# A change to a kernel

A Trainium2 kernel in raw Bass. Each change is traced through the code before it is run; then its result is given, and at the end why.

## The inputs

From the reference program:

~~~python
D_MODEL = 1024
BATCH = 1
SEQ = 256
DEPTH = 1
DEC_BATCH = 8
DEC_SEQ = 4
PAST_LEN = 1024
PAGE_SIZE = 128
MLA_HEADS = 8
MLA_NOPE = 64
MLA_ROPE = 32
MLA_V = 64
Q_LORA = 384
KV_LORA = 256
MLA_SCALE = (MLA_NOPE + MLA_ROPE) ** -0.5
DSA_HEADS = 8
DSA_KV_HEADS = 2
DSA_HEAD_DIM = 64
DSA_SCALE = DSA_HEAD_DIM ** -0.5
IDX_HEADS = 8
IDX_DIM = 64
IDX_ROPE = 32
IDX_TOPK_MAX = 256
IDX_W_SCALE = (IDX_HEADS * IDX_DIM) ** -0.5
REL_BUCKETS = 32
REL_MAX_DIST = 128
PEER_HEADS = 8
PEER_NKEYS = 128
PEER_EXPERTS = PEER_NKEYS * PEER_NKEYS
PEER_QDIM = 256
PEER_HALF = PEER_QDIM // 2
PEER_TOPK = 16
PEER_CHUNK = 256
ROPE_THETA = 10000.0
NORM_EPS = 1e-6
Q_BLOCK = 128
SPLITS = (Q_LORA, KV_LORA, MLA_ROPE, DSA_HEADS * DSA_HEAD_DIM, DSA_KV_HEADS * DSA_HEAD_DIM,
          DSA_KV_HEADS * DSA_HEAD_DIM, IDX_HEADS * IDX_DIM, IDX_DIM, IDX_HEADS)
D_IN = sum(SPLITS)
MIX_WIDTH = MLA_HEADS * MLA_V + DSA_HEADS * DSA_HEAD_DIM
kernel_name = 'hybrid_mla_dsa_peer_step'
~~~

The reference program's inputs, by name, type and shape:

~~~text
x_prompt: float32 [1, 256, 1024]
x_sample: float32 [8, 4, 1024]
cache_ckv: float32 [1, 80, 128, 256]
cache_krope: float32 [1, 80, 128, 32]
cache_k: float32 [1, 80, 128, 2, 64]
cache_v: float32 [1, 80, 128, 2, 64]
cache_kidx: float32 [1, 80, 128, 64]
page_table: int32 [8, 8]
rel_bias: float32 [32, 8]
g_attn: float32 [1, 1024]
w_in: float32 [1, 1024, 2024]
g_q: float32 [1, 384]
w_uq: float32 [1, 384, 768]
g_kv: float32 [1, 256]
w_uk: float32 [1, 256, 8, 64]
w_uv: float32 [1, 256, 8, 64]
w_out: float32 [1, 1024, 1024]
g_ffn: float32 [1, 1024]
w_pq: float32 [1, 1024, 2048]
peer_keys: float32 [1, 8, 2, 128, 128]
peer_u: float32 [1, 16384, 1024]
peer_v: float32 [1, 16384, 1024]
g_final: float32 [1024]
~~~

## The kernel

This version passes the check below. Parts that the changes do not touch are left out, as marked.

~~~python
import math
from contextlib import ExitStack
import numpy as np
import concourse.bass as bass
from concourse import mybir
F32 = mybir.dt.float32
U32 = mybir.dt.uint32
I32 = mybir.dt.int32
ALU = mybir.AluOpType
ACT = mybir.ActivationFunctionType
AX = mybir.AxisListType
DM, SEQ, NB, NT, PAST, PAGE = 1024, 256, 8, 4, 1024, 128
NPG = PAST // PAGE
NH, NOPE, ROPE, VD = 8, 64, 32, 64
QL, KVL = 384, 256
KG, HD = 2, 64
HR = NH // KG
IDX = 64
QKD = IDX + ROPE
# ... lines 20 to 24 left out
REL_B = 32
KEYS, EXPERTS, PTOP = 128, 128 * 128, 16
P = [128, 128, NB * NT]
ROW0 = [0, 128, 256]
SPL = [QL, KVL, ROPE, NH * HD, KG * HD, KG * HD, NH * IDX, IDX, NH]
OFF = [sum(SPL[:i]) for i in range(len(SPL))]
O_CQ, O_CKV, O_KR, O_QB, O_KB, O_VB, O_QI, O_KI, O_WI = OFF
DIN = sum(SPL)
# ... lines 33 to 36 left out
TAKEN = -3e38
GU = 1156
# ... lines 39 to 45 stand in the diff
CW = 256
RU, RV, RD = 7, 9, 4
PAIR = 2
WIDE = 128 // PAIR
RC = 8 * PAIR
GELU_LAG, SUM_LAG, V_LAG = 3, 6, 5
# ... lines 52 to 54 left out
CHOOSE, EARLY = 2, 44
PRELOADED = 4
SLOTS = [128, 128, 32]
BASE = [sum(SLOTS[:t]) for t in range(3)]
FRONT = 5 * W_IN + 4 * W_HEADS + 8 * W_PQ + 16 * CHOOSE
# ... lines 60 to 65 stand in the diff
for n in range(sum(SLOTS)):
    places = [*range(RU), *(RU + i for i, (a, b) in enumerate(U_GUESTS) if a <= n <= b)]
    last = {p: max([m for m in range(n) if U_PLACE[m] == p], default=-1) for p in places}
    U_PLACE.append(min(places, key=lambda p: (last[p], p)))
# ... lines 70 to 81 left out
    V_PLACE[n], V_USE[n] = V_LAST[n] % RV, V_LAST[n] // RV + 1
STAIR = 16 + 15 * 8
# ... lines 84 to 89 stand in the diff
        def sb(name, shape, dt=F32):
            return ctx.enter_context(nc.sbuf_tensor(name, shape, dt))
        def sem(name):
            return ctx.enter_context(nc.semaphore(name))
        ident = sb("ident", [128, 128])
        ropet = sb("ropet", [128, 3, 64])
        wide_c = sb("wide_consts", [128, WIDE_C])
        tri, sel32, sel64 = wide_c[:, 0:256], wide_c[:, 256:288], wide_c[:, 288:288 + WIDE]
        iota16 = wide_c[:, 352:368]
        newmask, rowsum = (wide_c[:, at:at + GRP * 32].rearrange("p (g c) -> p g c", g=GRP) for at in (368, 432))
        first_u = sb("first_u", [128, DM])
        g_turned = sb("g_attn_turned", [128, 8])
# ... lines 102 to 108 stand in the diff
        rep_fan, eps = wide_c[0:64, 496:752], wide_c[:, 752:753]
        rep = rep_fan[0:32, :].rearrange("p (b c) -> p b c", b=NB)
        w_uq = sb("w_uq_sb", [128, 3, NH * QKD])
        uk_t = sb("uk_t", [128, HR, KVL])
# ... lines 113 to 120 left out
        eid = [sb(f"eid{t}", [128, SLOTS[t]], U32) for t in range(3)]
        gate = [sb(f"gate{t}", [128, SLOTS[t]]) for t in range(3)]
        ckv_nat = sb("ckv_nat", [128, 3, KVL])
# ... lines 124 to 127 left out
        small = sb("small", [128, 128 + NB * NPG])
# ... lines 129 to 145 left out
        mix_f = sb("mix_t", [128, 1024])
        xn2 = mix_f
        mix_t = [mix_f[:, 0:8 * P[t]].rearrange("p (k n) -> p k n", k=8) for t in range(3)]
        ql_f = sb("ql_t", [128, 2048])
# ... lines 150 to 153 left out
        cq_t = qn_t[:, 0:3, :]
        qp_t = [qb_t, qn_t]
        shared = sb("shared", [128, SHARED])
# ... lines 157 to 175 left out
        cqn = region("cqn", 128, QL)
# ... lines 177 to 211 left out
        sc = region("sc", 128, 4, KEYS)
        sv = region("sv", 128, 16, PTOP)
        si = region("si", 128, 16, PTOP)
        si_u = region("si_u", 128, 16, PTOP).bitcast(U32)
        cv = region("cv", 128, NH, PTOP)
        ci = region("ci", 128, NH, PTOP).bitcast(U32)
        ca = region("ca", 128, NH, PTOP).bitcast(U32)
        ea = region("ea", 128, NH * PTOP)
        eb = region("eb", 128, NH * PTOP)
        eu = region("eu", 128, NH * PTOP).bitcast(U32)
        gt = region("gt", 128, NH, PTOP)
        placed = si.bitcast(U32)
        pa, pb = ca, carve(shared, 2176, 128, NH, PTOP).bitcast(U32)
# ... lines 225 to 230 stand in the diff
        upper_keys = keys_t[:, 8:16, :].rearrange("p a b -> p (a b)")
        OUT_0 = [xr_odd[:, :], upper_keys, guest[:, 0:1024], guest[:, 1024:2048]]
# ... lines 233 to 235 left out
        zs = [z, z, bias_df[0:32, 0:DIN]]
        loose = [first_u[:, :], more_u[:, :], more_v[:, :], g_fin[:, :]]
        z2_kept = [f[:, :, :].rearrange("p a b -> p (a b)") for f in spread]
        junk = [z[:, 0:DM], shared[:, 0:DM], shared[0:32, 2 * DM:3 * DM]]
# ... lines 240 to 247 stand in the diff
        xr = [xr_even[:, :], xr_odd[:, :]]
        banks = [ctx.enter_context(nc.psum_tensor(f"bank{i}", [128, 512], F32)) for i in range(NRING)]
        bank_full = [sem(f"bank{i}_full") for i in range(NRING)]
        bank_free = [sem(f"bank{i}_free") for i in range(NRING)]
        turn = {}
        def take(pe, name):
            n = turn[name] = len(turn)
            if n >= NRING:
                pe.wait_ge(bank_free[n % NRING], n // NRING)
            return banks[n % NRING]
        def full(ins, name):
            ins.then_inc(bank_full[turn[name] % NRING], 1)
        def ready(eng, name):
            n = turn[name]
            eng.wait_ge(bank_full[n % NRING], n // NRING + 1)
            return banks[n % NRING]
        def drained(ins, name):
            ins.then_inc(bank_free[turn[name] % NRING], 1)
        def read_done(eng, name):
            n = turn[name]
            eng.wait_ge(bank_free[n % NRING], n // NRING + 1)
        class Signal:
            def __init__(self, name, steps, unit=1):
                self.sem, self.unit, self.sent = sem(name), unit, 0
                self.at = {k: i + 1 for i, k in enumerate(steps)}
            def send(self, ins, step):
                self.sent += 1
                assert self.at[step] == self.sent, (self.at, step)
                ins.then_inc(self.sem, self.unit)
# ... lines 277 to 290 stand in the diff
        small_w_in = sem("small_w_in")
        x_in = [sem(f"x{t}_in") for t in tiles]
        y_out = sem("y_stored")
        w_in_slot = [sem(f"w_slot{i}_in") for i in range(4)]
# ... lines 295 to 298 left out
        page_ids_in = sem("page_ids_in")
        idx_in = [sem(f"index_pages{b}_in") for b in range(2)]
        lat_in = [sem(f"latent_pages{i}_in") for i in range(3)]
        kv_in = [sem(f"kv_pages{i}_in") for i in range(4)]
        scr_d_out, scr_s_out, bias_in = sem("scratch_d_out"), sem("scratch_s_out"), sem("bias_in")
        bias_row_out = sem("bias_row_stored")
        stored_z = sem("stored_z")
        x_root_ready = Signal("x_root_ready", tiles)
        cq_ready = Signal("cq_ready", tiles)
# ... lines 308 to 318 left out
        queries_ready = sem("sample_queries_ready")
# ... lines 320 to 328 left out
        first_pair_scored = sem("first_two_heads_of_a_quad_scored")
        gate_sub = sem("gate_sub")
        gate_exp = sem("gate_exp")
        slots_ready = sem("slots_ready")
        chain_v, chain_a = sem("vector_chain"), sem("scalar_chain")
        links = {"v": 0, "a": 0}
        def link(eng, ins):
            k, s = {id(nc.vector): ("v", chain_v), id(nc.scalar): ("a", chain_a)}[id(eng)]
            links[k] += 1
            ins.then_inc(s, 1)
            eng.wait_ge(s, links[k])
        def place(n):
# ... lines 341 to 350 left out
        def lodged(eng, w, c):
            i = [k for k in range(4) if (w, c) in LODGED[k]][0]
            eng.wait_ge(lodge_in[i], 16 * (LODGED[i].index((w, c)) + 1))
            return lodge_view(lodge[i], w, c)
        u_in = [sem(f"u{i}_in") for i in range(RU + 2)]
        v_in = [sem(f"v{i}_in") for i in range(RV + len(V_END))]
        dots_done = sem("dots_done")
        spread_done, sums_done = sem("spread_weights_of_quads_done"), sem("sums_of_quads_done")
        bias_s_in = sem("sample_bias_in")
# ... lines 360 to 362 left out
        class Experts:
# ... lines 364 to 371 left out
            def advance(self, w):
                self.weight += w
                self.log.append((self.t, w))
                assert self.weight <= SHARES[self.t], (self.t, self.weight)
                first, end = FIRST_SLOT[self.t:self.t + 2]
                until = first + (end - first) * self.weight // SHARES[self.t] - self.lag
                while self.n < until:
                    self.slot(max(self.t - 1, 0), self.n)
                    self.n += 1
            def closer(self, lag):
                first, end = FIRST_SLOT[self.t:self.t + 2]
# ... lines 383 to 388 left out
        T = nc.tensor
        V = nc.vector
        A = nc.scalar
        def mm(o, l, r, start=True, stop=True):
            return T.matmul(o, lhsT=l, rhs=r, start=start, stop=stop, skip_group_check=True)
        def tr(o, i):
# ... lines 395 to 414 stand in the diff
                full(i, ("z", c, t))
            def next_tiles_z(c, first, end):
# ... lines 417 to 458 left out
            experts = Experts("PE", sum_slot, SUM_LAG)
# ... lines 460 to 785 left out
            def first_wo_product(c, first, end):
                b = banks[turn["wo", c, 0] % NRING] if first else take(pe, ("wo", c, 0))
                if c == 0:
                    pe.wait_ge(out_0_in, 16 * 4)
# ... lines 790 to 811 left out
            def first_query_product():
                pe.wait_ge(first_pq_in, 32)
                pe.wait_ge(keys_in, 16)
# ... lines 815 to 831 left out
            def query_product(c, t):
                n = P[t]
                b = take(pe, ("pq", c, t))
                for half in range(2 if t == 2 else 0):
                    w = chunk_wait((t, "pq", 2 * c + half))
# ... lines 837 to 841 left out
                for q in range(4 if t < 2 else 0):
                    if (c, t) == (1, 0):
                        pe.wait_ge(pq_1_in, 16 * 4)
                        w = [quarter(PQ_1, q // 2, k) for k in range(8)]
                    else:
                        w = lodged(pe, "pq", c)[:, q // 2, :, :] if t == 0 else chunk_wait((t, "pq", 2 * c + q // 2))
                        w = [w[:, k, :] for k in range(8)]
                    j = q % 2
                    for k in range(8):
                        i = mm(b[:, q * n:(q + 1) * n], w[k][:, j * 128:(j + 1) * 128], xt[t][:, k, 0:n], k == 0, k == 7)
# ... lines 852 to 857 stand in the diff
                read_done(pe, ("pq", c, t))
                if t == 2:
# ... lines 860 to 875 left out
                if (c, t) == (2, 0):
                    pe.wait_ge(keys_in, 32)
                b = take(pe, ("sc", c, t))
# ... lines 879 to 888 stand in the diff
                    cq_turn(0)
                z_product(0, c)
# ... lines 891 to 896 stand in the diff
            for t in tiles:
                experts.front(t)
                heads_part(t)
                if t < 2:
                    if t == 0:
                        pe.wait_ge(consts_in, CONSTS_IN)
# ... lines 903 to 922 left out
                for c in range(4):
# ... lines 924 to 929 left out
                        query_product(c, t)
# ... lines 931 to 937 stand in the diff
            experts.rest(2)
# ... lines 939 to 944 left out
        def _(act):
            def copy(name, o, i, last=True, scale=1.0):
# ... lines 947 to 957 stand in the diff
                z1_kept_done.send(A.activation(o, acc[:, 512 * (c % 2):512 * (c % 2) + ZC[c]], ACT.Copy, scale=x_root[1]), c)
# ... lines 959 to 979 left out
            experts = Experts("Activation", gelu_slot, GELU_LAG)
            share = experts.share
            def root(step, cols=slice(4, 5)):
                s = small[0:P[step[1]], cols]
                square_ready.wait(act, step)
                root_ready.send(A.activation(s, s, ACT.Sqrt), step)
            def y_root(t):
# ... lines 987 to 990 left out
                act.wait_ge(sums_done, (BASE[t] + SLOTS[t]) // PAIR)
# ... lines 992 to 1002 left out
            def split(a, m, n):
                return a.rearrange("p (a b) -> p a b", a=m)[:, :, 0:n]
# ... lines 1005 to 1009 left out
            def index_relus(t):
                for g in range(HG[t]):
# ... lines 1012 to 1014 left out
                    drained(A.activation(relu[g % 2][:, :], b[:, :], ACT.Relu), ("idx", t, g))
                    share(1)
# ... lines 1017 to 1023 stand in the diff
                    cq_evac(t)
# ... lines 1025 to 1128 left out
            def sample():
# ... lines 1130 to 1160 left out
                def folded(kind, g):
                    k = ready(act, (kind + "fold", g))
                    for c in range(2):
# ... lines 1164 to 1167 left out
                        else:
                            half = slice(c * 64, c * 64 + 64)
# ... lines 1170 to 1198 left out
            def gate_exps(t, p):
                h, m = PARTS[t][p]
                g = gt[:, h:h + m, :]
                act.wait_ge(gate_sub, CHOSEN[t] + p + 1)
# ... lines 1203 to 1218 left out
            for t in tiles:
                root(("x", t), slice(5 + t, 6 + t))
# ... lines 1221 to 1227 stand in the diff
                b = ready(act, ("z", c, 0))
                copy(("z", c, 0), z[:, c * 512:c * 512 + ZC[c]], b[:, 0:ZC[c]], scale=x_root[0])
# ... lines 1230 to 1234 left out
            for t in tiles:
# ... lines 1236 to 1247 left out
                if t == 0:
                    act.wait_ge(consts_in, CONSTS_IN)
# ... lines 1250 to 1299 left out
        def _(dve):
            def dot_slot(t, n):
# ... lines 1302 to 1304 left out
                V.tensor_tensor_reduce(out=u, in0=u, in1=xr[j], scale=1.0, scalar=0.0,
                                       op0=ALU.mult, op1=ALU.add, accum_out=dots[:, k:k + 1]).then_inc(dots_done, 1)
# ... lines 1307 to 1314 left out
            experts = Experts("DVE", dot_slot, 0)
# ... lines 1316 to 1322 left out
            def norm(src, gain, o, col):
                a = small[0:src.shape[0], col:col + 1]
                return V.scalar_tensor_tensor(out=o, in0=src, scalar=a, in1=gain, op0=ALU.mult, op1=ALU.mult)
            def rms(src, gain, o, step, sig, t):
                square_ready.send(mean_square(src, DM, 4, o), step)
                root_ready.wait(dve, step)
# ... lines 1329 to 1332 left out
            def rope(t, src, heads, stride, o, o_stride):
# ... lines 1334 to 1355 left out
            def copies(t):
                n, zt = P[t], zs[t]
# ... lines 1358 to 1362 left out
            def norms(t):
                n, zt = P[t], zs[t]
                z_q, z_kv = zt[0:n, O_CQ:O_CQ + QL], zt[0:n, O_CKV:O_CKV + KVL]
                mean_square(z_q, QL, 0, cqn[0:n, :])
# ... lines 1367 to 1374 stand in the diff
                if t == 0:
# ... lines 1376 to 1378 left out
                else:
# ... lines 1380 to 1385 stand in the diff
                post_ready.send(copies(t) if t else i, t)
                link(V, rope(t, zt[0:n, O_QI:O_QI + 1], NH, IDX, qq[0:n, 0, 0:1], QKD))
# ... lines 1388 to 1410 left out
            def prompt(t):
# ... lines 1412 to 1414 left out
                first = mask
                for g in range(HG[t]):
                    read_done(dve, ("idx", t, g))
                    for j in range(hp):
# ... lines 1419 to 1421 left out
                        first = iscore[:, 0:nk]
# ... lines 1423 to 1428 left out
                def best(r):
                    src = iwork[:, 0:nk] if r else iscore[:, 0:nk]
                    link(V, V.max(small[:, 24:32], src))
                    link(V, V.match_replace(out=iwork[:, 0:nk], in_to_replace=small[:, 24:32], in_values=src,
                                            imm_value=TAKEN))
# ... lines 1434 to 1437 left out
                def add_mask(g):
# ... lines 1439 to 1442 left out
                    hs = slice(4 * g, 4 * g + 4)
                    link(V, V.tensor_tensor(bias_and_mask[:, hs, :], bias_d[:, hs, 128:256], free(iscore, (0, 4), (1, 128)), ALU.add))
                steps = [(k, g) for k in "md" for g in range(HG[t])]
                def logits(n, kind, g):
# ... lines 1447 to 1451 left out
                    if kind == "m":
                        add = free(mask, (0, hp), (1, nk))
# ... lines 1454 to 1516 left out
                    drained(V.tensor_scalar(relu_s[g], k[:, :], 0.0, wcol[:, g:g + 1], ALU.max, ALU.mult), ("is", b, g))
# ... lines 1518 to 1600 left out
            def top16(score, work, values, index, last=None):
# ... lines 1602 to 1608 left out
                if last:
                    drained(i, last)
# ... lines 1611 to 1619 left out
            def best_keys(t, h0, m, name):
                n, b = 128, ready(dve, name)
                top16([b[0:n, j * 128:(j + 1) * 128] for j in range(2 * m)], [sc[0:n, j, :] for j in range(2 * m)],
                      [sv[0:n, 2 * h0 + j, :] for j in range(2 * m)], [si_u[0:n, 2 * h0 + j, :] for j in range(2 * m)], name)
            def choose(t, p, pause):
                n, (h0, m) = 128, PARTS[t][p]
                hs = slice(h0, h0 + m)
                ks = slice(16 * h0, 16 * (h0 + m))
                pause()
                V.tensor_tensor(cand[:, 0:m, 0:16], free(sv[:, 2 * h0, 0:1], (32, m), (0, 16)),
                                free(sv[:, 2 * h0 + 1, 0:1], (32, m), (1, 16)), ALU.add)
                link(V, V.tensor_tensor(cand[:, 0:m, 16:STAIR].rearrange("p h (a b) -> p h a b", b=8),
                                        free(sv[:, 2 * h0, 1:2], (32, m), (1, 15), (0, 8)),
                                        free(sv[:, 2 * h0 + 1, 0:1], (32, m), (0, 15), (1, 8)), ALU.add))
                c_ = [cand[0:n, h, :] for h in range(m)]
                top16(c_, c_, [cv[0:n, h0 + h, :] for h in range(m)], [ci[0:n, h0 + h, :] for h in range(m)])
                pause()
                V.tensor_tensor(gt[0:n, hs, :], cv[0:n, hs, :], free(cv[0:n, h0, 0:1], (PTOP, m), (0, PTOP)),
                                ALU.subtract).then_inc(gate_sub, 1)
                for half, step in enumerate((1024.0, 128.0)):
                    V.scalar_tensor_tensor(out=free(placed[:, 2 * h0 + half, 0:1], (32, m), (1, 16)), in0=free(iota16[:, 0:1], (0, m), (1, 16)),
                                           scalar=step, in1=free(si_u[:, 2 * h0 + half, 0:1], (32, m), (1, 16)), op0=ALU.mult, op1=ALU.add)
                link(V, V.tensor_scalar(pa[:, hs, :], ci[:, hs, :], 0x1F8, 7, ALU.bitwise_and, ALU.logical_shift_left))
                V.scalar_tensor_tensor(out=pb[:, hs, :], in0=pa[:, hs, :], scalar=2048.0, in1=pa[:, hs, :],
                                       op0=ALU.is_ge, op1=ALU.mult)
                link(V, V.tensor_scalar(pa[:, hs, :], pa[:, hs, :], 1024.0, 0.0, ALU.subtract, ALU.max))
                link(V, V.scalar_tensor_tensor(out=pb[:, hs, :], in0=ci[:, hs, :], scalar=128.0, in1=pb[:, hs, :],
                                               op0=ALU.mult, op1=ALU.subtract))
                for half, (place, e) in enumerate(((pa, ea), (pb, eb))):
                    link(V, V.tensor_tensor(free(hot[:, 0, 0:1], (256, m), (16, PTOP), (1, 16)),
                                            free(place[:, h0, 0:1], (16, m), (1, PTOP), (0, 16)),
                                            free(placed[:, 2 * h0 + half, 0:1], (32, m), (0, PTOP), (1, 16)), ALU.bitwise_xor))
                    link(V, V.tensor_reduce(out=e[:, ks], in_=hot[:, 0:16 * m, :], axis=AX.X, op=ALU.min))
                    if half == 0:
                        pause()
                for j, q in SPREAD[t]:
# ... lines 1656 to 1661 stand in the diff
                gates = gt[:, :, :].rearrange("p h k -> p (h k)")
                for j, q in SPREAD[t]:
                    i = V.tensor_tensor(by_head(laid(t, p, j, q, gate[t]), m), by_head(picked(t, p, j, q, gates), m),
# ... lines 1665 to 1671 stand in the diff
            def picked(t, p, j, q, a):
                (h0, m), w, every = PARTS[t][p], PART[t], 128 // PART[t]
# ... lines 1674 to 1677 left out
            def x_turned(t):
                for c in range(2):
# ... lines 1680 to 1686 stand in the diff
                square_ready.send(mean_square(x_in_sb[t][0:n, :], DM, 5 + t, junk[t]), ("x", t))
                if t == 0:
# ... lines 1689 to 1691 left out
                if t == 2:
                    link(V, i)
                    for q in range(1, 4):
# ... lines 1695 to 1706 stand in the diff
                post(t)
                if t < 2:
                    if t == 0:
                        dve.wait_ge(consts_in, CONSTS_IN)
# ... lines 1711 to 1715 left out
                for c in (0, 1) if t else (1, 0):
# ... lines 1717 to 1722 left out
                    drained(i, ("wo", c, t))
# ... lines 1724 to 1726 left out
                if t == 0:
                    b = ready(dve, ("x2", 0, 0))
                    drained(V.tensor_tensor(xt[0][:, 0:4, :], b[:, :].rearrange("p (a b) -> p a b", a=4),
# ... lines 1730 to 1732 left out
                for c in range(4):
# ... lines 1734 to 1743 left out
                    elif c:
                        for i in range(2 if c == 1 else 0):
                            experts.advance(CHOOSE)
                        best_keys(t, 2 * c, 2, ("sc", c, t))
# ... lines 1748 to 1756 stand in the diff
                if t:
                    experts.rest(t - 1)
# ... lines 1759 to 1764 left out
            assert handovers["PE"] == handovers["Activation"] == handovers["DVE"]
            for t in (1, 2):
# ... lines 1767 to 1777 stand in the diff
                                ).then_inc(bias_in, 16)
            def fetch_v(n):
# ... lines 1780 to 1784 left out
                if n == END_X:
                    pool.wait_ge(sums_done, BASE[2] // PAIR + 1)
                elif n in V_END:
                    pool.wait_ge(dots_done, max(m for m in range(N_SLOTS) if U_PLACE[m] == V_END[n]) + 1)
                elif n >= RV:
                    pool.wait_ge(sums_done, V_LAST[n] // PAIR + 1)
# ... lines 1791 to 1793 left out
                ).then_inc(v_in[V_PLACE[n]], 16)
            for t in tiles:
# ... lines 1796 to 1802 stand in the diff
                        pool.wait_ge(sums_done, 1)
                    if n == U_GUESTS[1][0]:
                        pool.wait_ge(sums_done, BASE[1] // PAIR + 1)
                    if U_LAST[n] >= 0:
                        pool.wait_ge(dots_done, U_LAST[n] + 1)
                    nc.gpsimd.indirect_dma_start(
                        out=u_ring[U_PLACE[n]], out_offset=None, in_=inp["peer_u"],
                        in_offset=bass.IndirectOffsetOnAxis(ap=eid[t][:, j:j + 1], axis=0)).then_inc(u_in[U_PLACE[n]], 16)
# ... lines 1811 to 1815 left out
        def _(sp):
            def load(o, i, s):
                sp.dma_start(o, i).then_inc(s, 16)
# ... lines 1819 to 1836 stand in the diff
                else:
                    load(lodge[i].rearrange("p (h c) -> p h c", h=2),
# ... lines 1839 to 1858 left out
            def store_rows(t):
                n, zt = P[t], zs[t]
# ... lines 1861 to 1891 left out
            def output(t):
                y_ready.wait(sp, t)
                if t < 2:
# ... lines 1895 to 1910 stand in the diff
                load(o, i, consts_in)
# ... lines 1912 to 1954 left out
            sp.dma_start(zs[2], scr_z2).then_inc(z_in, 16)
# ... lines 1956 to 1966 left out
            for h in range(NH):
                sp.dma_start(bias_s[h * NT:(h + 1) * NT, 0:PAST + NT],
                             bass.AP(scr_s.tensor, h * NT * WS + NT - 1, [[WS - 1, NT], [1, PAST + NT]])).then_inc(bias_s_in, 16)
# ... lines 1970 to 1998 left out
def shape_constants():
    f = np.float32
    pos = np.concatenate([np.arange(SEQ), np.tile(PAST + np.arange(NT), NB)]).astype(f)
# ... lines 2002 to 2011 stand in the diff
    ht = np.arange(32) % NT
# ... lines 2013 to 2022 left out
    rope = np.zeros((3 * 128, 64), f)
    rope[0:288] = np.concatenate([cos, cos, -sin, sin], 1)
    tri = np.where(col <= np.arange(128)[:, None], 0, NEG)
    c = {
        "ident": np.eye(128),
        "rope": rope.reshape(3, 128, 64).transpose(1, 0, 2),
        "wide": np.concatenate([tri, sel, np.tile(np.arange(16), (128, 1)), newmask.reshape(128, -1), rowsum.reshape(128, -1),
# ... lines 2030 to 2036 stand in the diff
    a = {k: np.asarray(v) for k, v in inputs.items()}
    def columns(w):
        return w.reshape(8, 128, -1, CW).transpose(2, 1, 0, 3).reshape(-1, 128, 8 * CW)
    w_in = a["w_in"][0].reshape(8, 128, DIN)
    a["w_in"] = np.concatenate([w_in[:, :, 512 * c:512 * c + n].transpose(1, 0, 2).reshape(128, -1) for c, n in enumerate(ZC)], 1)
    half = NH * VD
    mixed = a["w_out"][0, half:].reshape(KG, HR, HD, DM).transpose(1, 0, 2, 3).reshape(half, DM)
    a["g_attn"] = a["g_attn"][0].reshape(8, 128).T
    a["g_ffn_turned"] = a["g_ffn"][0].reshape(8, 128).T
# ... lines 2046 to 2051 stand in the diff
    a["peer_keys"] = a["peer_keys"][0].transpose(3, 0, 1, 2).reshape(128, 2 * NH, KEYS)
    pool = a["cache_k"].shape[1]
# ... lines 2054 to 2068 left out
def kernel(**inputs):
# ... lines 2070 to 2072 left out
    arrays, inp, cst, out = {}, {}, {}, {}
    laid = laid_out(inputs)
    for name in INPUTS:
        a = np.ascontiguousarray(laid[name])
        arrays[f"in_{name}"] = a
        inp[name] = nc.dram_tensor(f"in_{name}", a.shape, mybir.dt.from_np(a.dtype), kind="ExternalInput").ap()
    inp["peer_u"], inp["peer_v"] = (inp[n].rearrange("l e d -> (l e) d") for n in ("peer_u", "peer_v"))
    for name, a in shape_constants().items():
        arrays[f"const_{name}"] = a
        cst[name] = nc.dram_tensor(f"const_{name}", a.shape, F32, kind="ExternalInput").ap()
    for name, shape in OUTPUTS.items():
        out[name] = nc.dram_tensor(f"out_{name}", shape, F32, kind="ExternalOutput").ap()
    scr_b = nc.dram_tensor("bias_rows", (NH, GU), F32, kind="Internal").ap()
# ... lines 2086 to 2091 left out
~~~

## The check

Each version is built for the chip and then run in the instruction-level simulator with its race detector on. The run must end, and the outputs must be finite and agree with the reference within bounds. A version can fail by a data race, a semaphore race, a deadlock, NaN or inf, wrong values, a read of memory that it has not written, or a refusal by the build. The simulator fills memory that was never written with NaN and refuses most reads of bytes that still belong to an earlier tile.

## Change 1, to the kernel above

~~~diff
--- before.py
+++ after.py
@@ -39,7 +39,7 @@
 WIDE_C, SHORT_C = 753, 33
 WD = 383
 WS = 1031
-FIRST_IN, HOT_IN, NORM_IN, POST_IN, CONSTS_IN = 16 * 2, 16 * 2, 16 * 3, 16 * 2, 16 * 5
+POST_IN, CONSTS_IN = 16 * 3, 16 * 5
 NRING = 4
 SHARED = 4800
 NW = 2
@@ -60,6 +60,8 @@
 SHARES = [18 * CHOOSE, FRONT + 12 + 9 * W_PROMPT, FRONT - 8 * CHOOSE + 3 * W_INDEX + 2 * STEPS * sum(W_MID.values())]
 PARTS = [[(0, 1), (1, 1), (2, 2), (4, 2), (6, 2)], [(2 * c, 2) for c in range(4)], [(0, 1), (1, 1)]]
 STARTS = [[16 * h for h, _ in p] for p in PARTS]
+STARTS[0].insert(1, 8)
+GIVEN = [sum(len(p) for p in STARTS[:t]) for t in range(3)]
 CHOSEN = [sum(len(p) for p in PARTS[:t]) for t in range(3)]
 U_GUESTS = [(24, 118), (144, sum(SLOTS) - 1)]
 U_PLACE, U_LAST, U_USE = [], [], []
@@ -84,6 +86,18 @@
 FIRST_SLOT = [0, EARLY, 128, 256]
 def free(ap, *dims):
     return bass.AP(ap.tensor, ap.offset, [list(ap.ap[0])] + [list(d) for d in dims])
+def bucket_runs():
+    dist = np.maximum(PAST + NT - 1 - np.arange(GU), 0)
+    nf = np.maximum(dist, 1).astype(np.float32)
+    large = 16 + (np.log(nf / np.float32(16)) / np.float32(math.log(8.0)) * np.float32(16)).astype(np.int32)
+    bucket = np.where(dist < 16, dist, np.minimum(large, REL_B - 1))
+    runs = []
+    for j, b in enumerate(bucket.tolist()):
+        if runs and runs[-1][0] == b:
+            runs[-1][2] += 1
+        else:
+            runs.append([b, j, 1])
+    return runs
 def build(nc, inp, cst, out, scr_b, scr_d, scr_s, scr_z2):
     ctx = ExitStack()
     with ctx:
@@ -102,7 +116,7 @@
         g_ffn_turned = sb("g_ffn_turned", [128, 8])
         g_ffn = sb("g_ffn_sb", [128, DM])
         g_fin = sb("g_fin_sb", [128, DM])
-        g_q = sb("g_q_sb", [128, QL])
+        g_q = sb("g_q_sb", [128, 3])
         g_kv = sb("g_kv_sb", [128, KVL])
         short_c = sb("short_consts", [32, SHORT_C])
         newmask_i, ones = short_c[:, 0:32], short_c[:, 32:33]
@@ -225,6 +239,7 @@
         q_pre = [shared[:, 2304 + 128 * i:2432 + 128 * i] for i in range(2)]
         cand = ql_f[:, 0:2 * STAIR].rearrange("p (h c) -> p h c", h=2)
         hot = ql_f[:, 512:1024].rearrange("p (s c) -> p s c", c=16).bitcast(U32)
+        first_cand, first_hot = shared[:, 2304:2304 + STAIR], shared[:, 2440:2696].bitcast(U32)
         lodge = [rows_f[:, 0:4096], rows_f[:, 4096:8192], rows_f[:, 8192:12288], wflat[:, :]]
         LODGED = [[("in", 0)], [("in", 1)], [("in", 2)], [("in", 3), ("pq", 2), ("pq", 3)]]
         guest = shared[:, SHARED - 2048:SHARED]
@@ -240,8 +255,7 @@
         x_root = [small[0:128, 5 + t:6 + t] for t in range(3)]
         x_in_sb = [x[0], x[1], shared[0:32, DM:2 * DM]]
         xt_in = [xt[0], rows_f[:, 12288:13312].rearrange("p (k n) -> p k n", k=8), xt_2[:, :].rearrange("p (k n) -> p k n", k=8)]
-        hot_u = ql_f[0:32, 0:GU]
-        relb = small[0:32, 120:128]
+        rel_t = mix_f[0:NH, 0:REL_B]
         bias_row = bias_df[0:NH, 0:GU]
         acc = ctx.enter_context(nc.psum_tensor("acc", [128, DM], F32))
         xr_even = ctx.enter_context(nc.psum_tensor("xr_even", [128, DM], F32))
@@ -277,14 +291,15 @@
             def wait(self, eng, step):
                 eng.wait_ge(self.sem, self.at[step] * self.unit)
         tiles = [0, 1, 2]
-        first_in = sem("first_consts_in")
-        w_in_half = sem("first_half_of_w_in_0_in")
+        ident_in, first_in, rel_in = sem("ident_in"), sem("g_attn_in"), sem("rel_bias_in")
+        w_in_quarter, w_in_half = sem("first_quarter_of_w_in_0_in"), sem("second_quarter_of_w_in_0_in")
+        w_uq_in, bias_row_ready = sem("w_uq_in"), sem("bias_row_ready")
         consts_in = sem("consts_in")
         z1_done = Signal("z_columns_of_tile_1_multiplied", range(4))
         z1_kept_done = Signal("z_columns_of_tile_1_evacuated", range(4))
-        hot_in, post_in, keys_in = sem("hot_in"), sem("post_consts_in"), sem("keys_in")
+        post_in, keys_in = sem("post_consts_in"), sem("keys_in")
         lodge_in = [sem(f"lodge{i}_in") for i in range(4)]
-        norm_in, out_0_in, pq_1_in = sem("norm_consts_in"), sem("first_half_of_w_out_in"), sem("second_block_of_w_pq_in")
+        g_q_in, out_0_in, pq_1_in = sem("g_q_in"), sem("first_half_of_w_out_in"), sem("second_block_of_w_pq_in")
         first_pq_in = sem("first_pq_in")
         loose_in, g_fin_in = sem("second_half_of_w_out_in"), sem("g_fin_in")
         z2_out, z_in = sem("z2_stored"), sem("z_loaded")
@@ -395,20 +410,16 @@
             return T.transpose(o, i, ident[0:i.shape[0], 0:i.shape[0]])
         @block.tensor
         def _(pe):
-            def bias_rows():
-                pe.wait_ge(hot_in, HOT_IN)
-                for c in range(3):
-                    w = min(512, GU - 512 * c)
-                    b = take(pe, ("bias", c))
-                    full(mm(b[0:NH, 0:w], relb, hot_u[:, c * 512:c * 512 + w]), ("bias", c))
             def z_product(t, c):
                 if c == 0:
-                    pe.wait_ge(w_in_half, 16)
+                    pe.wait_ge(w_in_quarter, 16)
                     w = lodge_view(lodge[0], "in", 0)
                 else:
                     w = lodged(pe, "in", c)
                 b = take(pe, ("z", c, t))
                 for k in range(8):
+                    if (c, k) == (0, 2):
+                        pe.wait_ge(w_in_half, 16)
                     if (c, k) == (0, 4):
                         lodged(pe, "in", 0)
                     i = mm(b[0:P[t], 0:ZC[c]], xt_in[t][:, k, :], w[:, k, 0:ZC[c]], k == 0, k == 7)
@@ -852,6 +863,8 @@
                     if t and q == 1:
                         w_even_used.send(i, (t, "pq", 2 * c))
                         share(W_PQ)
+                    if (c, t) == (1, 0) and q < 2:
+                        experts.advance(CHOOSE)
                 full(i, ("pq", c, t))
                 if t:
                     share(W_PQ)
@@ -879,10 +892,9 @@
                 for j in range(4):
                     i = mm(b[0:n, j * 128:(j + 1) * 128], qp_t[c % 2][:, j, 0:n], keys_t[:, 4 * c + j, :])
                 full(i, ("sc", c, t))
-            pe.wait_ge(first_in, FIRST_IN)
+            pe.wait_ge(ident_in, 16)
             pe.wait_ge(x_in[0], 16)
             transpose_x(0, "x")
-            bias_rows()
             read_done(pe, ("x", 0, 1))
             for c in range(4):
                 if c == 3:
@@ -891,6 +903,7 @@
                 if c in (1, 2):
                     pe.wait_ge(x_in[c], 16)
                     transpose_x(c, "x")
+            pe.wait_ge(w_uq_in, 16)
             pe.wait_ge(post_in, POST_IN)
             read_done(pe, ("x", 1, 1))
             read_done(pe, ("x", 2, 1))
@@ -931,7 +944,7 @@
                     if t == 1 or t == 2 and c % 2:
                         for i in range(4):
                             share(CHOOSE)
-                    for i in range((6, 2, 4, 6)[c] if t == 0 else 0):
+                    for i in range((4, 2, 4, 6)[c] if t == 0 else 0):
                         experts.advance(CHOOSE)
                 if t:
                     experts.rest(t - 1)
@@ -947,11 +960,6 @@
                 c = A.activation(o, i, ACT.Copy, scale=scale)
                 if last:
                     drained(c, name)
-            def bias_rows():
-                for c in range(3):
-                    w = min(512, GU - 512 * c)
-                    b = ready(act, ("bias", c))
-                    copy(("bias", c), bias_row[:, c * 512:c * 512 + w], b[0:NH, 0:w])
             def keep_z1(c):
                 z1_done.wait(act, c)
                 o = z[:, c * 512:c * 512 + ZC[c]]
@@ -1017,7 +1025,10 @@
             def cq_evac(t):
                 n = P[t]
                 b = ready(act, ("cq", t))
-                copy(("cq", t), cq_t[:, :, 0:n], split(b[:, 0:3 * n], 3, n))
+                if t == 0:
+                    act.wait_ge(g_q_in, 16)
+                for j in range(3):
+                    copy(("cq", t), cq_t[:, j, 0:n], b[:, j * n:(j + 1) * n], j == 2, g_q[:, j:j + 1])
             def heads_part(t):
                 n, r0 = P[t], ROW0[t]
                 if t:
@@ -1221,7 +1232,6 @@
                 if t < 2:
                     x_root_ready.wait(act, t)
                 if t == 0:
-                    bias_rows()
                     b = ready(act, ("z", 0, 0))
                     copy(("z", 0, 0), z[:, 0:512], b[:, :], scale=x_root[0])
             for c in range(1, 4):
@@ -1367,8 +1377,10 @@
                 square_ready.send(mean_square(z_kv, KVL, 1, ckv_nat[0:n, t, :]), ("z", t))
                 root_ready.wait(dve, ("z", t))
                 link(V, V.reciprocal(small[0:n, 0:2], small[0:n, 0:2]))
-                cq_ready.send(norm(z_q, g_q[0:n, :], cqn[0:n, :], 0), t)
-                norm(z_kv, g_kv[0:n, :], ckv_nat[0:n, t, :], 1)
+                cq_ready.send(V.tensor_scalar(cqn[0:n, :], z_q, small[0:n, 0:1], None, ALU.mult), t)
+            def latents(t):
+                n, zt = P[t], zs[t]
+                norm(zt[0:n, O_CKV:O_CKV + KVL], g_kv[0:n, :], ckv_nat[0:n, t, :], 1)
                 link(V, rope(t, zt[0:n, O_KR:O_KR + 1], 1, 32, kk[0:n, IDX:IDX + 1], 32))
             def post(t):
                 n, zt = P[t], zs[t]
@@ -1380,6 +1392,7 @@
                     dve.wait_ge(z_in, 16)
                 if t:
                     norms(t)
+                    latents(t)
                 link(V, rope(t, zt[0:n, O_KI:O_KI + 1], 1, 32, kk[0:n, 0:1], 32))
                 V.tensor_copy(kk[0:n, 32:IDX], zt[0:n, O_KI + 32:O_KI + IDX])
                 i = V.tensor_scalar(small[0:n, 16:24], zt[0:n, O_WI:O_WI + NH], IDX_W, None, ALU.mult)
@@ -1656,6 +1669,11 @@
                     i = V.scalar_tensor_tensor(out=laid(t, p, j, q, eid[t]), in0=picked(t, p, j, q, ea), scalar=float(KEYS),
                                                in1=picked(t, p, j, q, eb), op0=ALU.mult, op1=ALU.add)
                 i.then_inc(slots_ready, 1)
+                share_gates(t, p)
+                pause()
+            def share_gates(t, p):
+                n, (h0, m) = 128, PARTS[t][p]
+                hs = slice(h0, h0 + m)
                 dve.wait_ge(gate_exp, CHOSEN[t] + p + 1)
                 link(V, V.tensor_reduce(out=small[0:n, 96:96 + m], in_=gt[0:n, hs, :], axis=AX.X, op=ALU.add))
                 link(V, V.reciprocal(small[0:n, 104:104 + m], small[0:n, 96:96 + m]))
@@ -1665,7 +1683,61 @@
                                         free(small[PART[t] * j:PART[t] * (j + 1), 104:105], (1, m), (0, PTOP // (128 // PART[t]))),
                                         ALU.mult)
                 link(V, i)
-                pause()
+            def first_choice():
+                b = ready(dve, ("sc", "a", 0))
+                score = [b[:, 128 * j:128 * j + 128] for j in range(2)]
+                keys = [sc[:, j, :] for j in range(2)]
+                for j in range(2):
+                    i = V.max(sv[:, j, 0:8], score[j])
+                link(V, i)
+                for j in range(2):
+                    i = V.max_index(si_u[:, j, 0:8], sv[:, j, 0:8], score[j])
+                V.tensor_tensor(first_cand[:, 0:8], free(sv[:, 0, 0:1], (0, 8)), sv[:, 1, 0:8], ALU.add)
+                link(V, V.tensor_tensor(first_cand[:, 16:72].rearrange("p (a b) -> p a b", b=8), free(sv[:, 0, 1:2], (1, 7), (0, 8)),
+                                        free(sv[:, 1, 0:1], (0, 7), (1, 8)), ALU.add))
+                pick_eight(0, 72)
+                locate(0, 8)
+                V.match_replace(out=first_cand[:, 0:72], in_to_replace=cv[:, 0, 0:8], in_values=first_cand[:, 0:72], imm_value=TAKEN)
+                for j in range(2):
+                    i = V.match_replace(out=keys[j], in_to_replace=sv[:, j, 0:8], in_values=score[j], imm_value=TAKEN)
+                drained(i, ("sc", "a", 0))
+                read_done(dve, ("sc", "a", 0))
+                for j in range(2):
+                    i = V.max(sv[:, j, 8:16], keys[j])
+                link(V, i)
+                for j in range(2):
+                    V.max_index(si_u[:, j, 8:16], sv[:, j, 8:16], keys[j])
+                V.tensor_tensor(first_cand[:, 72:STAIR].rearrange("p (a b) -> p a b", b=8), free(sv[:, 0, 8:9], (1, 8), (0, 8)),
+                                free(sv[:, 1, 0:1], (0, 8), (1, 8)), ALU.add)
+                i = V.tensor_scalar(first_cand[:, 8:16], sv[:, 1, 8:16], sv[:, 0, 0:1], None, ALU.add)
+                link(V, i)
+                pick_eight(8, STAIR)
+                V.tensor_tensor(gt[:, 0, :], cv[:, 0, :], free(cv[:, 0, 0:1], (0, PTOP)), ALU.subtract).then_inc(gate_sub, 1)
+                locate(8, 16)
+                share_gates(0, 0)
+            def pick_eight(first, w):
+                k = slice(first, first + 8)
+                link(V, V.max(cv[:, 0, k], first_cand[:, 0:w]))
+                link(V, V.max_index(ci[:, 0, k], cv[:, 0, k], first_cand[:, 0:w]))
+            def locate(first, m):
+                k = slice(first, first + 8)
+                for half, step in enumerate((1024.0, 128.0)):
+                    V.scalar_tensor_tensor(out=placed[:, half, 0:m], in0=iota16[:, 0:m], scalar=step, in1=si_u[:, half, 0:m],
+                                           op0=ALU.mult, op1=ALU.add)
+                link(V, V.tensor_scalar(pa[:, 0, k], ci[:, 0, k], 0x1F8, 7, ALU.bitwise_and, ALU.logical_shift_left))
+                V.scalar_tensor_tensor(out=pb[:, 0, k], in0=pa[:, 0, k], scalar=2048.0, in1=pa[:, 0, k], op0=ALU.is_ge, op1=ALU.mult)
+                link(V, V.tensor_scalar(pa[:, 0, k], pa[:, 0, k], 1024.0, 0.0, ALU.subtract, ALU.max))
+                link(V, V.scalar_tensor_tensor(out=pb[:, 0, k], in0=ci[:, 0, k], scalar=128.0, in1=pb[:, 0, k], op0=ALU.mult, op1=ALU.subtract))
+                for half, (place, e) in enumerate(((pa, ea), (pb, eb))):
+                    o = first_hot[:, 128 * half:128 * half + 8 * m].rearrange("p (k c) -> p k c", c=m)
+                    link(V, V.tensor_tensor(o, free(place[:, 0, first:first + 1], (1, 8), (0, m)),
+                                            free(placed[:, half, 0:1], (0, 8), (1, m)), ALU.bitwise_xor))
+                    link(V, V.tensor_reduce(out=e[:, k], in_=o, axis=AX.X, op=ALU.min))
+                for j, q in SPREAD[0]:
+                    i = V.scalar_tensor_tensor(out=eid[0][WIDE * q:WIDE * q + WIDE, first + j:first + 8:PAIR],
+                                               in0=ea[WIDE * j:WIDE * j + WIDE, first + q:first + 8:PAIR], scalar=float(KEYS),
+                                               in1=eb[WIDE * j:WIDE * j + WIDE, first + q:first + 8:PAIR], op0=ALU.mult, op1=ALU.add)
+                i.then_inc(slots_ready, 1)
             PART, SPREAD = [WIDE, WIDE, 128], [[(0, 0), (0, 1), (1, 0), (1, 1)]] * 2 + [[(0, 0)]]
             def by_head(a, m):
                 return a.rearrange("p (h k) -> p h k", h=m)
@@ -1680,7 +1752,7 @@
                     b = ready(dve, ("x", t, c))
                     drained(V.tensor_tensor(xt_in[t][:, 4 * c:4 * c + 4, :], b[:, 0:4 * P[t]].rearrange("p (a b) -> p a b", a=4),
                                             free(g_turned[:, 4 * c:4 * c + 1], (1, 4), (0, P[t])), ALU.mult), ("x", t, c))
-            dve.wait_ge(first_in, FIRST_IN)
+            dve.wait_ge(first_in, 16)
             for t in tiles:
                 n = P[t]
                 dve.wait_ge(x_in[t], 16)
@@ -1695,12 +1767,13 @@
                         i = V.tensor_copy(x_root[2][32 * q:32 * q + 32, :], x_root[2][0:32, :])
                 x_root_ready.send(i, t)
             x_turned(1)
-            dve.wait_ge(norm_in, NORM_IN)
             read_done(dve, ("z", 1, 0))
             norms(0)
             x_turned(2)
             read_done(dve, ("z", 2, 0))
             link(V, copies(0))
+            dve.wait_ge(post_in, POST_IN)
+            latents(0)
             for t in tiles:
                 n = P[t]
                 experts.front(t)
@@ -1748,9 +1821,8 @@
                         choose(t, c + 1, lambda: experts.advance(CHOOSE))
                     else:
                         replicate(0, [1])
-                        best_keys(t, 0, 1, ("sc", "a", 0))
-                        ready(dve, ("pq", "b", 0))
-                        choose(t, 0, lambda: None)
+                        link(V, V.memset(first_cand[:, 8:16], TAKEN))
+                        first_choice()
                         replicate(0, [0])
                         best_keys(t, 1, 1, ("sc", "b", 0))
                         choose(t, 1, lambda: experts.advance(CHOOSE))
@@ -1767,11 +1839,16 @@
                 assert sum(w for u, w in handovers["DVE"] if u == t) == SHARES[t], (t, sum(w for u, w in handovers["DVE"] if u == t))
         @block.gpsimd
         def _(pool):
-            read_done(pool, ("bias", 2))
+            pool.wait_ge(rel_in, 16)
+            for b, first, n in bucket_runs():
+                i = nc.gpsimd.tensor_copy(bias_row[:, first:first + n], free(rel_t[:, b:b + 1], (0, n)))
+            i.then_inc(bias_row_ready, 1)
+            pool.wait_ge(bias_row_ready, 1)
             nc.gpsimd.dma_start(scr_b, bias_row).then_inc(bias_row_out, 16)
             pool.wait_ge(bias_row_out, 16)
             nc.gpsimd.dma_start(scr_s.rearrange("(h t) c -> h t c", h=NH), bass.AP(scr_b.tensor, 0, [[GU, NH], [0, NT], [1, WS]])
                                 ).then_inc(scr_s_out, 16)
+            pool.wait_ge(lodge_in[3], 16)
             nc.gpsimd.dma_start(scr_d, bass.AP(scr_b.tensor, GU - 384, [[0, 128], [GU, NH], [1, WD]])).then_inc(scr_d_out, 16)
             pool.wait_ge(scr_d_out, 16)
             nc.gpsimd.dma_start(bias_d[:, :, :], bass.AP(scr_d.tensor, 127, [[NH * WD - 1, 128], [WD, NH], [1, 256]])
@@ -1796,7 +1873,7 @@
                 for j in range(SLOTS[t]):
                     n = BASE[t] + j
                     if j in STARTS[t]:
-                        pool.wait_ge(slots_ready, CHOSEN[t] + STARTS[t].index(j) + 1)
+                        pool.wait_ge(slots_ready, GIVEN[t] + STARTS[t].index(j) + 1)
                     if n in (2, 6):
                         z1_done.wait(pool, {2: 0, 6: 1}[n])
                     if n == U_GUESTS[0][0]:
@@ -1819,18 +1896,19 @@
             def bcast(src, n):
                 return bass.AP(src.tensor, src.offset, [[0, 128], [1, n]])
             sp.dma_start(x[0][:, :], inp["x_prompt"][0, 0:128, :]).then_inc(x_in[0], 16)
-            load(ident[:, :], cst["ident"], first_in)
+            load(ident[:, :], cst["ident"], ident_in)
+            load(rel_t, inp["rel_bias"], rel_in)
             load(g_turned[:, :], inp["g_attn"], first_in)
-            norm_consts = [(ropet[:, :, :], cst["rope"]), (g_q[:, :], bcast(inp["g_q"], QL)), (g_kv[:, :], bcast(inp["g_kv"], KVL))]
-            post_consts = [(w_uq[:, :, :], inp["w_uq"]), (uk_t[:, :, :], inp["w_uk"])]
-            assert 16 * len(norm_consts) == NORM_IN and 16 * len(post_consts) == POST_IN
+            post_consts = [(ropet[:, :, :], cst["rope"]), (g_kv[:, :], bcast(inp["g_kv"], KVL)), (uk_t[:, :, :], inp["w_uk"])]
+            assert 16 * len(post_consts) == POST_IN
             consts = [(g_ffn_turned[:, :], inp["g_ffn_turned"]), (wide_c[:, :], cst["wide"]), (short_c[:, :], cst["short"]), (g_ffn[:, :], bcast(inp["g_ffn"], DM)),
                       (w_uv[:, :, :], inp["w_uv"])]
             assert 16 * len(consts) == CONSTS_IN
             def lodge_columns(w, c):
                 i = [k for k in range(4) if (w, c) in LODGED[k]][0]
                 if (w, c) == ("in", 0):
-                    load(lodge[0][:, 0:2048], inp["w_in"][:, 0:2048], w_in_half)
+                    load(lodge[0][:, 0:1024], inp["w_in"][:, 0:1024], w_in_quarter)
+                    load(lodge[0][:, 1024:2048], inp["w_in"][:, 1024:2048], w_in_half)
                     load(lodge[0][:, 2048:4096], inp["w_in"][:, 2048:4096], lodge_in[0])
                 elif w == "in":
                     load(lodge[i][:, 0:8 * ZC[c]], inp["w_in"][:, 4096 * c:4096 * c + 8 * ZC[c]], lodge_in[i])
@@ -1895,16 +1973,14 @@
                     sp.dma_start(out["y_p"][t * 128:(t + 1) * 128, :], xn2[:, :]).then_inc(y_out, 16)
                 for q in range(0 if t < 2 else 2):
                     sp.dma_start(out["y_s"][:, 256 * q:256 * q + 256], xn2[32 * q:32 * q + 32, 0:256]).then_inc(y_out, 16)
-            load(relb, inp["rel_bias"], hot_in)
-            load(hot_u, cst["hot"], hot_in)
             lodge_columns("in", 0)
             lodge_columns("in", 1)
             load(x[1][:, :], inp["x_prompt"][0, 128:256, :], x_in[1])
             load(x_in_sb[2], inp["x_sample"].rearrange("b t d -> (b t) d"), x_in[2])
             lodge_columns("in", 2)
-            for o, i in norm_consts:
-                load(o, i, norm_in)
+            load(g_q[:, :], inp["g_q"], g_q_in)
             lodge_columns("in", 3)
+            load(w_uq[:, :, :], inp["w_uq"], w_uq_in)
             for o, i in post_consts:
                 load(o, i, post_in)
             for o, i in consts:
@@ -2002,10 +2078,6 @@
     inv = (f(10000.0) ** (-np.arange(16, dtype=f) / f(16))).astype(f)
     ang = pos[:, None] * inv
     cos, sin = np.cos(ang).astype(f), np.sin(ang).astype(f)
-    dist = np.maximum(PAST + NT - 1 - np.arange(GU), 0)
-    nf = np.maximum(dist, 1).astype(f)
-    large = 16 + (np.log(nf / f(16)) / f(math.log(8.0)) * f(16)).astype(np.int32)
-    bucket = np.where(dist < 16, dist, np.minimum(large, REL_B - 1))
     col = np.arange(256)[None, :] - 128
     r = np.arange(32)
     b, t = r // NT, r % NT
@@ -2030,7 +2102,6 @@
                                 np.concatenate([rep.reshape(32, -1), np.tile(fan, (1, 2)), np.zeros((64, 256))], 0),
                                 np.full((128, 1), EPS)], 1),
         "short": np.concatenate([newmask_i, np.ones((32, 1))], 1),
-        "hot": np.arange(REL_B)[:, None] == bucket[None, :],
     }
     return {k: np.ascontiguousarray(v, dtype=f) for k, v in c.items()}
 def laid_out(inputs):
@@ -2046,6 +2117,8 @@
     a["w_out"] = columns(np.concatenate([a["w_out"][0, 0:half], mixed], 0))
     a["w_out_last"] = a["w_out"][2:4].reshape(2, 128, 8, CW).transpose(1, 2, 0, 3).reshape(128, -1)
     a["w_pq"] = columns(a["w_pq"][0])
+    a["rel_bias"] = a["rel_bias"].T
+    a["g_q"] = a["g_q"].reshape(3, 128).T
     a["w_uk"] = a["w_uk"][0].reshape(KVL, HR, 128).transpose(2, 1, 0)
     a["w_uq"] = a["w_uq"][0].reshape(3, 128, -1).transpose(1, 0, 2)
     a["w_uv"] = a["w_uv"][0].reshape(2, 128, -1).transpose(1, 0, 2)
~~~

### Trace

1. Hunks in order.
- Constants: `POST_IN` = 48; `STARTS[0]` = [0, 8, 16, 32, 64, 96]; `GIVEN` = [0, 6, 10]; `bucket_runs()` added.
- `g_q` becomes [128, 3]. `first_cand` = `shared[:, 2304:2440]`, `first_hot` = `shared[:, 2440:2696]`; both lie over `q_pre` (2304:2560).
- `rel_t` = `mix_f[0:8, 0:32]`; `hot_u` and `relb` go. New semaphores: `ident_in`, `rel_in`, `w_in_quarter`, `w_uq_in`, `bias_row_ready`, `g_q_in`.
- PE: `bias_rows` goes, `w_in` block 0 is waited for in three parts, two `advance` calls move into `query_product`.
- ACT: `bias_rows` goes, `cq_evac` scales by `g_q`.
- DVE: `norms` is split, `latents` added, `share_gates` split off, `first_choice` replaces `best_keys`/`choose` for part 0; `ready(dve, ("pq", "b", 0))` and the `norm_in` wait go.
- Pool: builds `bias_row`, waits on `lodge_in[3]`, uses `GIVEN`.
- SP and host: loads regrouped, `rel_bias` and `g_q` transposed.

2. `w_in` block 0. Block 0 is 4096 columns, 512 per k. k = 0, 1 lie in 0:1024 (`w_in_quarter`), k = 2, 3 in 1024:2048 (`w_in_half` at `(0, 2)`), k = 4 to 7 in 2048:4096 (`lodged` at `(0, 4)`). Each load has its own semaphore and a wait for 16, so each read is covered.

3. Split constants. `ident_in`, `first_in`, `g_q_in` and `w_uq_in` each get one DMA and a wait for 16. `post_in` gets three DMAs and both PE and DVE wait for the full 48. `norms(0)` no longer reads `g_q` or `g_kv`; `latents(0)` reads `g_kv` and `ropet` after `dve.wait_ge(post_in, POST_IN)`. Does `copies(0)` read `ropet` before that wait? Its body is left out. `latents(0)` reads `small[:, 1:2]`, which the reciprocal wrote under `link`.

4. PSUM ring. Removing three `take` calls shifts every later turn by 3. `NRING` = 4 and each wait value comes from `turn[name]`. The matching ACT `drained` calls go too, so the counts on each bank stay in step.

5. Shares. PE at t = 0 had 6+2+4+6 = 18 advances. Now it has 4+2+4+6 = 16, plus 2 at q = 0, 1 in `query_product(1, 0)`, which is 18 = `SHARES[0]`/`CHOOSE`. DVE: `choose` still pauses three times, and the old part 0 paused with `lambda: None`, so its total is unchanged. The handover log holds the same entries. PE now does slots inside an open group on bank ("pq", 1, 0), between q groups; the body of `sum_slot` is left out.

6. `slots_ready`. `first_choice` sends two increments (`locate(0, 8)`, `locate(8, 16)`), parts 1 to 4 send four more: 6 = `GIVEN[1]`. Tile 1 adds 4 and reaches 10 = `GIVEN[2]`. Pool waits for 1 at j = 0, 2 at j = 8, 3 at j = 16, 6 at j = 96, 7 at tile 1, j = 0, and 12 at the last. `gate_sub` still gets one increment for part 0, so `CHOSEN` holds for `gate_exps`.

7. Pool bias rows. `rel_t` arrives under `rel_in`. The copies write disjoint columns of partitions 0 to 7, all served by one Q7 core. Only the last copy increments `bias_row_ready`, and the DMA waits for it. The runs cover all 1156 columns. Could a later `mix_f` write overtake the Pool reads? That chain runs through `bias_in` and attention in lines left out. `lodge_in[3]` ≥ 16 is a value PE already waits for in `lodged(pe, "in", 3)`; the later `pq` loads are issued in lines left out.

8. `first_choice`, neighbours on DVE. After `link`, two `max_index` calls write `si_u[:, j, 0:8]` unlinked. The adds that follow read only `sv`, and a `link` follows. `pick_eight(0, 72)` reads `first_cand[:, 0:72]`: 0:8 unlinked but ahead of the linked add, 8:16 from the memset, 16:72 from the add. `locate` writes `placed`; three links pass before the xor reads it. `match_replace` on `first_cand[:, 0:72]` is followed by `drained` and `read_done`, which wait on the last instruction. The write to `first_cand[:, 8:16]` comes after that wait. `gt[:, 0, :]` reads `cv` after two links. Each read has a wait behind its writer.

9. Values. Candidate c ≥ 16 gives row (c−16)/8+1: for c = 16, `pa` = 16·128−1024 = 1024 (row 1) and `pb` = 2048−2048 = 0. For c = 71: 64·128 = 8192, `pa` = 7168 (row 7), `pb` = 9088−8192 = 896 (column 7). The top 8 sums need rows and columns below 8, so 0:72 suffices. Masking 8:16 loses nothing, since column 8 and above has 8 better entries. Round two adds rows 8 to 15 at 72:136 and row 0, columns 8:16. `first_hot` uses 128·half + 8m ≤ 256. `eid` columns `first+j:first+8:2` cover 0 to 7, then 8 to 15; whether this matches `laid`/`picked` for the gates rests on lines left out, though the slices follow `SPREAD`.

10. Overlap with `q_pre`. Who uses `shared[:, 2304:2560]` at t = 0? The printed order is `replicate(0, [1])`, memset, `first_choice()`, `replicate(0, [0])`, `best_keys(… ("sc", "b", 0))`. The names "a" and "b" point to the first query product split into two heads, and `q_pre` has two halves of 128. The uses of `q_pre` are left out, so its lifetime cannot be fixed from printed lines. What is printed: the memset on 2312:2320 stands before `ready(dve, ("sc", "a", 0))`, so nothing printed orders it after the matmuls of ("sc", "a", 0). The old code waited on ("sc", "a", 0) and on ("pq", "b", 0) before touching `cand` and `hot` in `ql_f`; moving to `shared` is what lets the second wait go.

11. Following step 10. `q_pre[0]` is 2304:2432 and `q_pre[1]` is 2432:2560. The memset falls inside `q_pre[0]`, and `first_hot` inside `q_pre[1]`. If `q_pre` holds the queries scored in ("sc", "a", 0), PE reads them with no wait tying those reads to the memset, and ACT's fill is equally unordered. If `q_pre` serves only `query_product` at `t == 2`, many DVE and PE waits lie between. The `half in range(2 if t == 2 else 0)` loop has two halves, and only at `t == 2`. The printed lines do not show a conflict.

12. Removed `ready(dve, ("pq", "b", 0))`. It ordered DVE after PE's last weight reads of the first query product. `first_choice` writes, among others, `sv`, `si`, `si_u`, `cv`, `ci`, `pa`, `pb`, `ea`, `eb`, `gt`. `sv` and `si_u` were written before that wait in the old code; the others after it. Their offsets in `shared` and where the first `w_pq` block sits are left out. The relocation of only `cand` and `hot` suggests `ql_f` held those weights.

13. Weighing. Counts in steps 5 and 6 agree, load waits close in steps 2 and 3, and the selection arithmetic holds in step 9. No fault is certain from printed lines. The possible ones are a race over `q_pre` (steps 10, 11) and a race from the dropped wait (step 12). The riskiest printed access is the early gather's read of `eid[0][:, 0:8]`, closed by `pool.wait_ge(slots_ready, GIVEN[t] + STARTS[t].index(j) + 1)`. The forecast is a pass, with a data race as the main risk.

Verdict before the run: it passes the check (chance of passing: 57 in 100).

### Result

The version passed the check. It also gave the right result on a Trainium2 chip.

## Why change 1 passed

A near version failed with a data race:

~~~text
RaceCondition: Single-core race (core 0)
WRITE(shared) without proper synchronization with prior op WRITE(shared) which is DVE instruction #142, but this WRITE is only synchronized with DVE instructions through #139.
Prior Instruction I-5384 : DVE MatchReplace out=[dt.float32@shared_set+2304:[[4800, 128], [1, 72]]] in=[dt.float32@shared_set+1280:[[4800, 128], [1, 8]], dt.float32@shared_set+2304:[[4800, 128], [1, 72]]] imm_value=-3e+38 
[cut]
~~~

From that version to this one:

~~~diff
--- before.py
+++ after.py
@@ -1698,4 +1698,5 @@
                 pick_eight(0, 72)
                 locate(0, 8)
+                V.match_replace(out=first_cand[:, 0:72], in_to_replace=cv[:, 0, 0:8], in_values=first_cand[:, 0:72], imm_value=TAKEN)
                 for j in range(2):
                     i = V.match_replace(out=keys[j], in_to_replace=sv[:, j, 0:8], in_values=score[j], imm_value=TAKEN)
@@ -1707,5 +1708,4 @@
                 for j in range(2):
                     V.max_index(si_u[:, j, 8:16], sv[:, j, 8:16], keys[j])
-                V.match_replace(out=first_cand[:, 0:72], in_to_replace=cv[:, 0, 0:8], in_values=first_cand[:, 0:72], imm_value=TAKEN)
                 V.tensor_tensor(first_cand[:, 72:STAIR].rearrange("p (a b) -> p a b", b=8), free(sv[:, 0, 8:9], (1, 8), (0, 8)),
                                 free(sv[:, 1, 0:1], (0, 8), (1, 8)), ALU.add)
~~~

The tightest place is `first_cand[:, 8:16]`, which two DVE instructions write after the linked `memset` has filled it. `match_replace(out=first_cand[:, 0:72], ...)` rewrites it, and round two fills it with `tensor_scalar(first_cand[:, 8:16], ...)`.

The deciding rule comes from the message: a second write by DVE to the same bytes must follow a wait or an explicit drain that covers the first, even on the same engine. The Trainium skill page "VectorE: DVE Perf Modes" measures the hazard for read-after-write. For write-after-write it does not say.

Here the `match_replace` stands ahead of the two `match_replace` calls on `keys`. `drained` increments on the last of them and `read_done(dve, ("sc", "a", 0))` waits for it. The `link` after `V.max(sv[:, j, 8:16], keys[j])` adds a second wait, and both come before the write to 8:16.

The near version issued the same instruction after the two `max_index` calls, behind both waits. The message names it: MatchReplace, output at `shared_set+2304`, 72 wide. The numbering fits, with the linked `max` as #139, the two `max_index` calls next and the `match_replace` as #142.

The later write is cut from the message. The printed order identifies it as the `tensor_scalar`: the only other write before the next `link` is the add, which writes 72:136 and does not overlap. The near version on a chip: not run.

The trace in hindsight. The forecast was right. Step 8 decided it by placing the write to `first_cand[:, 8:16]` after `read_done`. Step 13 named the `eid` gather as the riskiest access instead of this pair.

- Step 5, "pauses three times", is false. `choose` pauses four times, and 4 parts × 4 + 2 = 18. Its phrase "inside an open group" is also wrong: each q group ends at `k == 7`, before the `advance` call.
- Step 11, "`first_hot` inside `q_pre[1]`", is false. It spans 2440:2696, which is 136 columns past 2560.

Steps 3, 5, 7 and 9 to 12 rested partly on left-out lines, and steps 10 to 12 guessed what `q_pre` and `ql_f` hold. The detector reported no race over `q_pre` or from the dropped `("pq", "b", 0)` wait. The correct outputs settle the `eid` and gate layout.

To carry over. When a DVE sequence is reordered or split into rounds over one buffer, list every pair of instructions whose outputs overlap, including an in-place `match_replace` over a wide range. Check that a semaphore wait or an explicit drain covering the first write stands between them.
